# A change to a kernel

A Trainium2 kernel in raw Bass. Each change is traced through the code before it is run; then its result is given, and at the end why.

## The inputs

From the reference program:

~~~python
D_MODEL = 2048
BATCH = 1
SEQ = 256
DEPTH = 1
D_CONV = 512
N_CONV_GROUPS = 4
D_ATT = 1024
N_HEADS = 8
HEAD_DIM = 128
D_CFM = 512
N_CFM_GROUPS = 4
D_MIX = D_CONV + D_ATT + D_CFM
D_IN = 3 * D_CONV + 3 * D_ATT + 2 * D_CFM
SHORT_CONV_W = 3
CFM_CONV_W = 31
MOBA_BLOCK = 256
MOBA_TOPK = 3
Q_CHUNK = 64
N_GROUPS = 4
EXPERTS_PER_GROUP = 8
N_EXPERTS = N_GROUPS * EXPERTS_PER_GROUP
TOPK_IN_GROUP = 2
D_EXPERT = 512
ROW_BLOCK = 128
EPS = 1e-6
NEG = -1e30
kernel_name = 'hymba_parallel_conv_moba_conformer_hmoe'
_drawn_inputs = setup_inputs
def setup_inputs(seed: int = 0) -> dict:
    key = jax.random.key(seed)
    ks = jax.random.split(key, 20)
    L, D = DEPTH, D_MODEL
    def nrm(k, shape, scale):
        return jax.random.normal(k, shape, jnp.float32) * scale
    return {
        'x': nrm(ks[0], (BATCH, SEQ, D), 1.0),
        'norm1_g': 1.0 + nrm(ks[1], (L, D), 0.01),
        'w_in': nrm(ks[2], (L, D, D_IN), D ** -0.5),
        'conv_a_w': nrm(ks[3], (L, SHORT_CONV_W, D_CONV), SHORT_CONV_W ** -0.5),
        'conv_c_w': nrm(ks[4], (L, CFM_CONV_W, D_CFM), CFM_CONV_W ** -0.5),
        'conv_c_b': nrm(ks[5], (L, D_CFM), 0.01),
        'ln_c_g': 1.0 + nrm(ks[6], (L, D_CFM), 0.01),
        'ln_c_b': nrm(ks[7], (L, D_CFM), 0.01),
        'w_out': nrm(ks[8], (L, D_MIX, D), D_MIX ** -0.5),
        'norm2_g': 1.0 + nrm(ks[9], (L, D), 0.01),
        'router_g_w': nrm(ks[10], (L, D, N_GROUPS), D ** -0.5),
        'router_g_b': nrm(ks[11], (L, N_GROUPS), 0.01),
        'router_e_w': nrm(ks[12], (L, D, N_EXPERTS), D ** -0.5),
        'router_e_b': nrm(ks[13], (L, N_EXPERTS), 0.01),
        'w_gate': nrm(ks[14], (L, N_EXPERTS, D, D_EXPERT), D ** -0.5),
        'w_up': nrm(ks[15], (L, N_EXPERTS, D, D_EXPERT), D ** -0.5),
        'w_down': nrm(ks[16], (L, N_EXPERTS, D_EXPERT, D), D_EXPERT ** -0.5),
        'final_g': 1.0 + nrm(ks[17], (D,), 0.01),
    }
def setup_inputs(seed=0):
    import zlib
    import numpy as np
    out = dict(_drawn_inputs(seed))
    spreads = {}
    factors = {'norm1_g': 2.909,
     'conv_c_b': 3.441,
     'ln_c_g': 14.004,
     'ln_c_b': 49.054,
     'norm2_g': 3.218,
     'router_g_b': 8.883,
     'router_e_b': 19.693,
     'final_g': 180.779}
    for name, (base, spread) in spreads.items():
        noise = np.random.default_rng([zlib.crc32(name.encode()), seed]).standard_normal(out[name].shape)
        drawn = base * np.exp(spread * noise) if base else spread * noise
        out[name] = __import__('jax').numpy.asarray(drawn.astype(out[name].dtype))
    for name, factor in factors.items():
        out[name] = (out[name] * factor).astype(out[name].dtype)
    return out
~~~

## The kernel

This version passes the check below. Parts that the changes do not touch are left out, as marked.

~~~python
from contextlib import ExitStack
import concourse.bass as bass
from concourse import mybir
ALU = mybir.AluOpType
ACT = mybir.ActivationFunctionType
AX = mybir.AxisListType
F32 = mybir.dt.float32
F32R = mybir.dt.float32r
I32 = mybir.dt.int32
U32 = mybir.dt.uint32
P = 128
S = 256
T = S // P
D = 2048
C = D // P
NB = 512
J = NB // P
# ... lines 18 to 21 left out
E = GROUPS * PER_GROUP
SLOTS = 2 * S
W_ROWS = 64
OVER = SLOTS // W_ROWS - 1
HD = D // 2
# ... lines 27 to 29 left out
CW = C * NB // STAGES
MASKED = -3.0e33
COL_BG, COL_CG, COL_XV, COL_Q, COL_K, COL_V, COL_A, COL_GATE = 0, 512, 1024, 1536, 2560, 3584, 4608, 5120
FIRST_BLOCKS = [COL_A, COL_GATE, COL_CG, COL_XV, COL_BG]
N_FIRST = len(FIRST_BLOCKS)
# ... lines 35 to 48 stand in the diff
        def sem(name):
            return ctx.enter_context(nc.semaphore(name))
        x_tok = sb("x_tok", [P, T, D])
# ... lines 52 to 56 left out
        pick = sb("pick", [P, T, SLOTS], F32R)
        chosen = sb("chosen", [P, 3, T, E])
        starts = sb("starts", [P, E + OVER + 1])
        counts = sb("counts", [P, E + OVER])
# ... lines 61 to 67 left out
        ring = [sb(f"ring{k}", [P, PIECE]) for k in range(PIECES)]
        spare = sb("spare", [P, 2 * CW])
        ZC = S + TAPS_A - 1
# ... lines 71 to 78 left out
        zone_u = sb("zone_u", [P, max(Z0 + J * ZC, (C + 1) * SLOTS)])
        def u3(at, a_, b_, pat="p (a b) -> p a b"):
# ... lines 81 to 83 left out
        h_tok_c = zone_u[:, 0:T * D].rearrange("p (t k c) -> p t c k", t=T, c=C)
        h2T = u3(T * D, C, S)
        par = zone_u[0:N_PAR, T * D:T * D + NB]
        rg = zone_u[:, T * D + NB:T * D + NB + C * GROUPS]
        re = zone_u[:, T * D + 2 * NB:T * D + 2 * NB + C * E]
        qT, kT = u3(Q0, HALF_HEADS, S), u3(K0, HALF_HEADS, S)
        v_tok = u3(V0, T, NB)
        cvT, tmpT = u3(CV0, J, S), u3(TMP0, J, S)
        sqT = u3(TMP0, J, S)
        hcT, zT = u3(HC0, J, HCW), u3(Z0, J, ZC)
        logits = u3(TMP0, HALF_HEADS, SOFT)
        x_sorted = u3(0, C, SLOTS)
# ... lines 96 to 101 stand in the diff
        before = sb("before", [P, P])
        g1 = sb("g1", [P, C])
        g2 = sb("g2", [P, C])
        rbias = sb("rbias", [GROUPS + E, 1])
        small = sb("small", [P, 72])
        lg = sb("lg", [P, T, GROUPS + E])
        r4 = sb("r4", [P, 4, T, GROUPS])
        r8 = sb("r8", [P, 6, T, PER_GROUP])
        sq_parts = r8[:, 5, :, 0:D // NB]
# ... lines 111 to 127 stand in the diff
        silu_g = sb("silu_g", [P, NB])
        hidden = sb("hidden", [W_ROWS, NB])
        final_w = sb("final_w", [P, D])
# ... lines 131 to 133 left out
        bank = [ctx.enter_context(nc.psum_tensor(f"bank{i}", [P, NB], F32)) for i in range(8)]
# ... lines 135 to 139 left out
        lo_made = sem("lo_made")
        used = sem("used")
        consts = sem("consts")
# ... lines 143 to 175 left out
        y_act = sem("y_act")
# ... lines 177 to 204 left out
        tables_ready = sem("tables_ready")
        piece_loaded = [sem(f"piece_loaded{k}") for k in range(PIECES)]
        in_used = sem("in_used")
        down_used = sem("down_used")
        win_ready = sem("win_ready")
        silu_done = sem("silu_done")
        hidden_ready = sem("hidden_ready")
        turn_started = sem("turn_started")
# ... lines 213 to 227 stand in the diff
        def col(i, n=1):
            return small[:, i:i + n]
        SS, MS, RT_, RSTD = col(0, 2), col(2, 2), col(4, 2), col(6, 2)
        NMAX, ESUM, ERCP, MAX = (small[:, 8 * i:8 * i + 8] for i in range(1, 5))
        GM, GS, GR, PGRP, KM4 = (col(20 + 2 * i, 2) for i in range(5))
        EM, ES, ER, Q1, Q2, KM8 = (col(30 + 2 * i, 2) for i in range(6))
# ... lines 234 to 243 stand in the diff
        def chunk(n):
            return n + 1
        def columns(w, c0):
            return [w[:, m * CM:(m + 1) * CM, bass.ds(c0, NB)] for m in range(STAGES)]
# ... lines 248 to 255 stand in the diff
                    sp.wait_ge(lo_made, chunk(4 * b + (m - 4)))
                dst = stage[m][:, :]
                if len(src.shape) == 3:
                    dst = dst.rearrange("p (c n) -> p c n", c=CM)
                sp.dma_start(dst, src).then_inc(w_loaded[m], 16)
        def split_hi(act, b, br, m):
            act.wait_ge(w_loaded[m], b * 16 + 16)
            if not (isinstance(b, int) and 4 * b + m < PARTS):
                act.wait_ge(used, chunk(4 * b + (m - PARTS)))
            nc.scalar.activation(w_hi[(br + m) % PARTS][:, :], stage[m][:, :], ACT.Copy).then_inc(hi_made, 1)
        def split_lo(dve, b, br, m):
            i = (br + m) % PARTS
            dve.wait_ge(hi_made, chunk(4 * b + m))
            nc.vector.tensor_tensor(w_lo[i][:, :], stage[m][:, :], w_hi[i][:, :].bitcast(F32),
# ... lines 270 to 278 stand in the diff
            for t in range(T):
                sp.dma_start(x_tok[:, t, :], a["x"][0, t * P:(t + 1) * P, :]).then_inc(x_loaded[t], 16)
            for row, src in ((R_WA, a["conv_a_w"][0]), (R_WC, a["conv_c_w"][0]), (R_CB, a["conv_c_b"]),
                             (R_LG, a["ln_c_g"]), (R_LB, a["ln_c_b"])):
                sp.dma_start(par[row:row + src.shape[0], :], src).then_inc(par_loaded, 16)
            sp.dma_start(g1[:, :], a["norm1_g"][0].rearrange("(p c) -> p c", c=C)).then_inc(par_loaded, 16)
            for n, c0 in enumerate(FIRST_BLOCKS):
                load(sp, n, columns(w_in, c0))
                if n == 0:
                    sp.dma_start(g2[:, :], a["norm2_g"][0].rearrange("(p c) -> p c", c=C)).then_inc(router_loaded, 16)
                    sp.dma_start(rg[:, :], a["router_g_w"][0].rearrange("(p c) g -> p (c g)", c=C)).then_inc(router_loaded, 16)
                    sp.dma_start(re[:, :], a["router_e_w"][0].rearrange("(p c) g -> p (c g)", c=C)).then_inc(router_loaded, 16)
                    sp.dma_start(rbias[0:GROUPS, :], a["router_g_b"].rearrange("o g -> g o")).then_inc(router_loaded, 16)
                    sp.dma_start(rbias[GROUPS:, :], a["router_e_b"].rearrange("o g -> g o")).then_inc(router_loaded, 16)
            with sp.Fori(0, N_HALVES) as f:
                for m, c0 in enumerate((COL_Q, COL_K, COL_V)):
# ... lines 295 to 332 stand in the diff
                with sp.Fori(E, E + OVER) as t:
                    e = sp.value_load(over_i[0:1, bass.ds(t - E, 1)], min_val=0, max_val=E - 1)
                    load_expert(t, e)
            for t in range(T):
                for i, half in enumerate(FINAL_HALVES):
                    sp.wait_ge(fin_ready, 2 * t + i + 1)
                    sp.dma_start(out[t * P:(t + 1) * P, half], x_tok[:, t, half]).then_inc(stored, 16)
            sp.wait_ge(stored, 16 * 2 * T)
        @block.gpsimd
        def _(pool):
            step = [0]
            def link(ins):
# ... lines 345 to 351 stand in the diff
            pool.affine_select(out=ident[:, :], in_=ident[:, :], compare_op=ALU.not_equal, fill=1.0,
                               base=0, pattern=[[-1, P]], channel_multiplier=1).then_inc(consts, 1)
            pool.iota(bias_d[:, 0:P], pattern=[[1, P]], base=0, channel_multiplier=-1,
                      allow_small_or_imprecise_dtypes=True)
            link(pool.iota(bias_d[:, P:3 * P], pattern=[[1, 2 * P]], base=-P, channel_multiplier=-1,
                           allow_small_or_imprecise_dtypes=True))
            pool.affine_select(out=bias_d[:, 0:P], in_=bias_d[:, 0:P], compare_op=ALU.is_ge, fill=MASKED,
                               base=0, pattern=[[-1, P]], channel_multiplier=1).then_inc(consts, 1)
            pool.affine_select(out=bias_d[:, P:3 * P], in_=bias_d[:, P:3 * P], compare_op=ALU.is_ge, fill=MASKED,
                               base=P, pattern=[[-1, 2 * P]], channel_multiplier=1).then_inc(consts, 1)
            link(pool.memset(before[:, :], 1.0))
            pool.affine_select(out=before[:, :], in_=before[:, :], compare_op=ALU.is_ge, fill=0.0,
# ... lines 364 to 371 stand in the diff
            pool.tensor_copy(rw[:, :, 0:GROUPS], rg.rearrange("p (c g) -> p c g", c=C)).then_inc(rw_ready, 1)
            pool.tensor_copy(rw[:, :, GROUPS:], re.rearrange("p (c g) -> p c g", c=C)).then_inc(rw_ready, 1)
            pool.wait_ge(rw_ready, 2)
# ... lines 375 to 405 stand in the diff
            def link(ins):
                step[0] += 1
                ins.then_inc(act_step, 1)
                act.wait_ge(act_step, step[0])
# ... lines 410 to 412 left out
            for t in range(T):
                act.wait_ge(x_loaded[t], 16)
                nc.scalar.activation(h_tok[:, t, :], x_tok[:, t, :], ACT.Square, accum_out=SS[:, t:t + 1]).then_inc(sum_sq, 1)
# ... lines 416 to 434 left out
            def a_out():
                act.wait_ge(pads, 2)
                act.wait_ge(used, chunk(3))
                for j in range(J):
                    nc.scalar.activation(hcT[:, j, TAPS_C - 1:HCW], bank[j][:, 0:S], ACT.Copy).then_inc(proj_act, 1)
            def gate_out():
                act.wait_ge(used, chunk(7))
                for j in range(J):
                    nc.scalar.activation(tmpT[:, j, :], bank[4 + j][:, 0:S], ACT.Sigmoid).then_inc(proj_act, 1)
            def cg_out():
                act.wait_ge(used, chunk(11))
                for j in range(J):
                    nc.scalar.activation(zT[:, j, TAPS_A - 1:ZC], bank[j][:, 0:S], ACT.Copy).then_inc(proj_act, 1)
# ... lines 448 to 451 left out
            for j in range(J):
                act.wait_ge(y_f32, j + 1)
                nc.scalar.activation(yT_hi[:, j, :], tmpT[:, j, :], ACT.Copy).then_inc(y_hi_made, 1)
            with act.Fori(0, N_HALVES) as f:
# ... lines 456 to 460 left out
                act.wait_ge(used, chunk(4 * b0 + 3))
                for j in range(J):
                    nc.scalar.activation(qT[:, j, :], bank[4 + j][:, 0:S], ACT.Copy, scale=float(P) ** -0.5).then_inc(proj_act, 1)
# ... lines 464 to 472 left out
                for h in range(HALF_HEADS):
                    act.wait_ge(neg_max, g + (h + 1))
                    for lo, hi, i in ((0, P, 2 * h), (P, 3 * P, 2 * h + 1)):
                        nc.scalar.activation(logits[:, h, lo:hi], logits[:, h, lo:hi], ACT.Exp, bias=NMAX[:, i:i + 1],
                                             accum_out=ESUM[:, i:i + 1]).then_inc(exps, 1)
                split_hi(act, b0 + 3, nb, 0)
                split_hi(act, b0 + 3, nb, 1)
                act.wait_ge(used, chunk(4 * b0 + 11))
                for t in range(T):
                    nc.scalar.activation(v_tok[:, t, :], bank[4 + t][:, :], ACT.Copy).then_inc(proj_act, 1)
                for h in range(HALF_HEADS):
                    act.wait_ge(probs_turned, g + (h + 1))
                    nc.scalar.activation(logits[:, h, :], bank[TURN_BANK[h]][:, 0:SOFT], ACT.Copy).then_inc(probsT_ready, 1)
                for h in range(HALF_HEADS):
                    act.wait_ge(att_out, g + (h + 1))
                    nc.scalar.activation(yT_hi[:, bass.ds(g + (J + h), 1), :].rearrange("p a s -> p (a s)"),
                                         bank[OUT_BANK[h]][:, 0:S], ACT.Copy).then_inc(y_hi_made, 1)
                split_hi(act, b0 + 3, nb, 2)
            for j in range(J):
                act.wait_ge(ln_centred, j + 1)
                nc.scalar.activation(sqT[:, j, :], cvT[:, j, :], ACT.Square).then_inc(ln_square, 1)
# ... lines 494 to 500 left out
            for j in range(J):
                act.wait_ge(ln_out, j + 1)
                nc.scalar.activation(yT_hi[:, 3 * J + j, :], cvT[:, j, :], ACT.Copy).then_inc(y_hi_made, 1)
            nc.scalar.activation(warm[:, :], warm[:, :], ACT.Sqrt)
            def squares(b):
                for t in range(T):
                    act.wait_ge(mixed_added, 2 * b + t + 1)
                    nc.scalar.activation(zone_u[:, (2 * b + t) * NB:(2 * b + t + 1) * NB], x_tok[:, t, b * NB:(b + 1) * NB],
                                         ACT.Square, accum_out=sq_parts[:, t, b:b + 1]).then_inc(sq_made, 1)
# ... lines 510 to 521 left out
            for t in range(T):
                act.wait_ge(h_ready, T + t + 1)
                act.wait_ge(used, chunk(4 * MOE_BLOCK0 - 1))
                nc.scalar.activation(h2_hi[:, t, :], h_tok[:, t, :], ACT.Copy).then_inc(h2_hi_made, 1)
# ... lines 526 to 530 left out
            nc.scalar.activation(cntT, bank[5][0:E, 0:P], ACT.Copy).then_inc(cnt_copied, 1)
            for c in range(1, C, 2):
                act.wait_ge(sorted_done, c + 1)
                nc.scalar.activation(x_sorted[:, c, :], bank[c % 4][:, :], ACT.Copy,
                                     scale=g2[:, c:c + 1]).then_inc(sorted_act, 1)
# ... lines 536 to 579 stand in the diff
            def link(ins):
                step[0] += 1
                ins.then_inc(dve_step, 1)
                dve.wait_ge(dve_step, step[0])
            V = nc.vector
            def rstd_of(n):
                dve.wait_ge(sum_sq, 2 * n)
                V.tensor_scalar(MS, SS, 1.0 / D, EPS, ALU.mult, ALU.add).then_inc(mean_sq, 1)
                dve.wait_ge(root, n)
                link(V.reciprocal(RSTD, RT_))
            dve.sem_inc(att_copied, HALF_HEADS)
            rstd_of(1)
            for t in range(T):
                V.tensor_scalar(h_tok[:, t, :], x_tok[:, t, :], RSTD[:, t:t + 1], None, ALU.mult).then_inc(h_ready, 1)
# ... lines 594 to 609 left out
            def gated(m):
# ... lines 611 to 617 left out
                for j in range(J):
                    V.tensor_scalar(cvT[:, j, :], hcT[:, j, 0:S], parT[:, j, R_WC:R_WC + 1],
                                    parT[:, j, R_CB:R_CB + 1], ALU.mult, ALU.add).then_inc(conv_tap, 1)
            def taps(first, last):
                with dve.Fori(first, last) as i:
                    for j in range(J):
                        dve.wait_ge(conv_tap, i * J + (j + 1 - J))
                        V.scalar_tensor_tensor(cvT[:, j, :], hcT[:, j, bass.ds(i, S)], parT[:, j, bass.ds(i + R_WC, 1)],
                                               cvT[:, j, :], ALU.mult, ALU.add).then_inc(conv_tap, 1)
# ... lines 627 to 631 left out
            def xv_out(m):
                if m == 1:
                    dve.wait_ge(used, chunk(4 * 3 + 3))
# ... lines 635 to 662 left out
            with dve.Fori(0, N_HALVES) as f:
# ... lines 664 to 701 left out
                for h in range(HALF_HEADS):
                    dve.wait_ge(y_hi_made, g + (J + h + 1))
                    at = bass.ds(g + (J + h), 1)
# ... lines 705 to 725 left out
            def add_mixed(b):
                dve.wait_ge(used, chunk(4 * (OUT_BLOCK0 + b) + 3))
                for t in range(T):
                    at = x_tok[:, t, b * NB:(b + 1) * NB]
# ... lines 730 to 745 left out
            V.tensor_scalar(logitsT, bank[5][0:GROUPS + E, 0:S], rbias[:, 0:1], None, ALU.add).then_inc(lt_copied, 1)
# ... lines 747 to 752 left out
            V.tensor_tensor(r4[:, 0], lgrp, spread(GM, GROUPS), ALU.subtract).then_inc(rt_in, 1)
# ... lines 754 to 770 left out
            V.tensor_tensor(r8[:, 0], r8[:, 2], spread(EM, PER_GROUP), ALU.subtract).then_inc(rt_in, 1)
# ... lines 772 to 791 left out
            V.tensor_tensor(chosen[:, 2], chosen[:, 0], chosen[:, 1], ALU.add).then_inc(chosen_ready, 1)
            for t in range(T):
                dve.wait_ge(h2_hi_made, t + 1)
                V.tensor_tensor(h2_lo[:, t, :], h_tok[:, t, :], h2_hi[:, t, :].bitcast(F32),
                                ALU.subtract).then_inc(h2_lo_made, 1)
            dve.wait_ge(pos_done, 1)
            posv = bank[4][:, 128:128 + T * E].rearrange("p (t e) -> p t e", t=T)
            for k in range(2):
                link(V.tensor_tensor(r32[:, k], chosen[:, k], posv, ALU.mult))
                link(V.tensor_reduce(SLOT[:, k * T:(k + 1) * T], r32[:, k], AX.X, ALU.add))
            dve.wait_ge(consts, CONSTS + 1)
            for t in range(T):
# ... lines 804 to 825 stand in the diff
                link(V.tensor_copy(start, starts[:, 0:E]))
                for i in range(OVER):
                    link(V.scalar_tensor_tensor(mask, left, float(W_ROWS), ramp[:, :], ALU.is_gt, ALU.mult))
                    link(V.tensor_reduce(KOV[:, i:i + 1], mask, AX.X, ALU.max))
                    link(V.tensor_scalar(mask, ramp[:, :], KOV[:, i:i + 1], None, ALU.is_equal))
                    V.scalar_tensor_tensor(start, mask, float(W_ROWS), start, ALU.mult, ALU.add)
                    link(V.scalar_tensor_tensor(left, mask, -float(W_ROWS), left, ALU.mult, ALU.add))
                    link(V.tensor_tensor(now, mask, start, ALU.mult))
# ... lines 834 to 876 stand in the diff
                                           ALU.mult, ALU.mult).then_inc(fin_ready, 1)
        @block.tensor
        def _(pe):
            M = nc.tensor
# ... lines 881 to 896 left out
            pe.wait_ge(consts, FIRST_CONSTS)
# ... lines 898 to 903 left out
            def parts(b, br, m):
                pe.wait_ge(lo_made, chunk(4 * b + m))
# ... lines 906 to 911 left out
            def channels(b, br, banks, before_chunk=None):
                for m in range(STAGES):
# ... lines 914 to 916 left out
                    for j in range(J):
                        for i in range(CM):
                            c, at = m * CM + i, slice(i * NB + j * P, i * NB + (j + 1) * P)
# ... lines 920 to 922 left out
            def rows(b, br, banks, left_hi, left_lo, before_chunk=None):
                for m in range(STAGES):
# ... lines 925 to 927 left out
                    for i in range(CM):
                        c, at = m * CM + i, slice(i * NB, (i + 1) * NB)
# ... lines 930 to 941 left out
            with pe.Fori(0, N_HALVES) as f:
# ... lines 943 to 965 left out
                for h in range(HALF_HEADS):
# ... lines 967 to 970 left out
                    M.matmul(dst[:, P:S], v_tok[:, 1, hd], logits[:, h, 2 * P:SOFT], start=False, stop=True).then_inc(att_out, 1)
# ... lines 972 to 990 left out
            pe.wait_ge(mixed_added, 2 * (D // NB))
# ... lines 992 to 1005 left out
            pe.wait_ge(consts, CONSTS)
# ... lines 1007 to 1017 left out
            for t in range(T):
                ins = M.matmul(bank[4][:, 224:224 + E], ones[:, :], chosen[:, 2, t, :], start=(t == 0), stop=(t == T - 1))
# ... lines 1020 to 1022 left out
            for c in range(C):
                if c >= 4:
                    pe.wait_ge(sorted_act if c % 2 else sorted_dve, (c - 4) // 2 + 1)
                for t in range(T):
                    M.matmul(bank[c % 4][:, :], h2_hi_c[:, t, c, :], pick[:, t, :], start=(t == 0), stop=False)
                    ins = M.matmul(bank[c % 4][:, :], h2_lo_c[:, t, c, :], pick[:, t, :], start=False, stop=(t == T - 1))
# ... lines 1029 to 1072 stand in the diff
    import numpy as np
    import concourse.bacc as bacc
    from concourse.bass_utils import run_bass_kernel_spmd
    nc = bacc.Bacc("TRN2", target_bir_lowering=False, num_devices=1)
    arrays, aps = {}, {}
    for name in _INS:
        arr = np.ascontiguousarray(inputs[name])
# ... lines 1080 to 1086 stand in the diff
~~~

## The check

Each version is built for the chip and then run in the instruction-level simulator with its race detector on. The run must end, and the outputs must be finite and agree with the reference within bounds. A version can fail by a data race, a semaphore race, a deadlock, NaN or inf, wrong values, a read of memory that it has not written, or a refusal by the build. The simulator fills memory that was never written with NaN and refuses most reads of bytes that still belong to an earlier tile. The race detector takes semaphore waits and drains, with what follows from them, as order. Queue order serves between TensorE's matmuls and transposes, except in the row-tile case below; on another engine it does not order a compute instruction's write after an earlier compute instruction's read, whatever the distance. It also counts as data races, when nothing orders them, two engines on one PSUM bank and 32-partition quadrant, reads included; two matmuls from different row tiles of one tiling mode into one bank and quadrant; and two Pool instructions in which different Q7 cores both read or both write the same 16 partitions, the cores being counted from each operand's start partition. A wait on an engine's compute instruction covers its earlier compute instructions. Most reads of SBUF or PSUM bytes last written under another tensor's name are refused, padding included.

## Change 1, to the kernel above

~~~diff
--- before.py
+++ after.py
@@ -35,14 +35,16 @@
 N_HALVES = N_HEADS // HALF_HEADS
 OUT_BLOCK0 = N_FIRST + 3 * N_HALVES
 MOE_BLOCK0 = OUT_BLOCK0 + D // NB
-PIECES = 6
-PIECE = C * NB // 2
+QUARTERS = 4
+PIECES = 2 * QUARTERS + J
+PIECE = C * NB // QUARTERS
+RETURNS = 2 * (D // NB)
 assert MOE_BLOCK0 % 3 == 0 and PARTS == 3 and C % STAGES == 0
 R_WA, R_WC = 0, TAPS_A
 R_CB = R_WC + TAPS_C
 R_LG, R_LB = R_CB + 1, R_CB + 2
 N_PAR = R_LB + 1
-def hybrid_moe_program(nc, a, out, y_sorted):
+def hybrid_moe_program(nc, a, out):
     with ExitStack() as ctx:
         def sb(name, shape, dt=F32):
             return ctx.enter_context(nc.sbuf_tensor(name, shape, dt))
@@ -96,6 +98,9 @@
         x_sorted_pad = zone_u[:, C * SLOTS:C * SLOTS + P]
         win = spare[:, 0:C * W_ROWS].rearrange("p (c n) -> p c n", c=C)
         hiddenT = spare[:, C * W_ROWS:C * W_ROWS + J * W_ROWS]
+        GA0 = C * W_ROWS + J * W_ROWS
+        gates_now = spare[:, GA0:GA0 + T * P].rearrange("p (t r) -> p t r", t=T)
+        gatesT = spare[:, GA0 + T * P:GA0 + 2 * T * P]
         ident = sb("ident", [P, P])
         warm = sb("warm", [1, 1])
         ones = sb("ones", [P, P])
@@ -111,17 +116,15 @@
         r32 = sb("r32", [P, 4, T, E])
         logitsT = zone_u[0:GROUPS + E, C * SLOTS + 2 * P:C * SLOTS + 2 * P + S]
         cntT = zone_u[0:E, C * SLOTS + P:C * SLOTS + 2 * P]
-        row_of = sb("row_of", [P, E + OVER])
+        rank = sb("rank", [P, T, E + OVER])
+        gate_of = sb("gate_of", [P, T, E + OVER])
+        pos = sb("pos", [P, T, E])
+        sq_final = sb("sq_final", [P, T, D // NB])
         ramp = sb("ramp", [P, E])
         iota_row = sb("iota_row", [P, SLOTS])
-        iota_p = sb("iota_p", [P, 1])
+        iota_win = sb("iota_win", [P, 2 * W_ROWS])
         start_i = sb("start_i", [1, E + OVER + 1], I32)
-        count_i = sb("count_i", [1, E + OVER], I32)
         over_i = sb("over_i", [1, 2 * OVER], I32)
-        row_i = sb("row_i", [P, E + OVER], I32)
-        row_now = sb("row_now", [P, 1], I32)
-        row_p = sb("row_p", [P, 3])
-        slot_i = sb("slot_i", [P, 2 * T], I32)
         with ExitStack() as mixers:
             y_hi, y_lo = (mixers.enter_context(nc.sbuf_tensor(n, [P, C * S], F32R)) for n in ("y_hi", "y_lo"))
         y_rows = sb("y_rows", [P, HD])
@@ -213,15 +216,15 @@
         hidden_turned = sem("hidden_turned")
         hiddenT_ready = sem("hiddenT_ready")
         y_dve = sem("y_dve")
-        row_ready = sem("row_ready")
-        y_stored = sem("y_stored")
-        store_started = sem("store_started")
-        rows_free = sem("rows_free")
         fg_loaded = sem("fg_loaded")
-        slot_ready = sem("slot_ready")
-        gathered = [[sem(f"gathered{k}_{t}") for t in range(T)] for k in range(2)]
+        gates_made = sem("gates_made")
+        gates_turned = sem("gates_turned")
+        gatesT_ready = sem("gatesT_ready")
+        scattered = sem("scattered")
+        returned = sem("returned")
+        fin_squared = sem("fin_squared")
+        crowd_step = sem("crowd_step")
         fin_ms = sem("fin_ms")
-        fin_added = sem("fin_added")
         fin_root = sem("fin_root")
         fin_ready = sem("fin_ready")
         stored = sem("stored")
@@ -234,10 +237,9 @@
         GATE1, GATE2, TOP = col(42, 2), col(44, 2), col(46, 2)
         SLOT = small[:, 48:52]
         KOV, NONE = small[:, 52:52 + OVER], small[:, 52 + OVER:52 + 2 * OVER]
-        ROW_Q, ROW_H, ROW_2 = (row_p[:, i:i + 1] for i in range(3))
         UPPER = slice(W_ROWS, 2 * W_ROWS)
         FINAL_HALVES = (slice(0, D // 2), slice(D // 2, D))
-        FIRST_CONSTS, CONSTS = 2, 7
+        FIRST_CONSTS, CONSTS = 2, 6
         w_in = a["w_in"][0].rearrange("(p c) n -> p c n", c=C)
         w_out = a["w_out"][0].rearrange("(c p) n -> p c n", p=P)
         CM = C // STAGES
@@ -248,8 +250,8 @@
         def expert_pieces(e):
             gate, up, down = (a[n][0][bass.ds(e, 1)].rearrange("e (p x) n -> p (e x n)", p=P)
                               for n in ("w_gate", "w_up", "w_down"))
-            first, second = slice(0, PIECE), slice(PIECE, 2 * PIECE)
-            return [gate[:, first], up[:, first], gate[:, second], up[:, second], down[:, first], down[:, second]]
+            quarter = [slice(q * PIECE, (q + 1) * PIECE) for q in range(QUARTERS)]
+            return [w[:, at] for at in quarter for w in (gate, up)] + [down[:, at] for at in quarter]
         def load(sp, b, chunks):
             for m, src in enumerate(chunks):
                 if not (isinstance(b, int) and b == 0):
@@ -270,9 +272,8 @@
                                     ALU.subtract).then_inc(lo_made, 1)
         def x_sorted_from(first):
             return zone_u[:, bass.ds(first, C * SLOTS)].rearrange("p (c n) -> p c n", c=C)[:, :, 0:W_ROWS]
-        def gathered_rows(k, t):
-            return ring[k][:, t * D:(t + 1) * D]
         SCORE_BANK, TURN_BANK, OUT_BANK = (6, 7, 0, 1), (2, 3, 6, 7), (4, 5, 0, 1)
+        BACK_BANK, LAST_BANK, BACK_ORDER = (1, 3, 6, 7), (0, 2, 4, 5), (0, 2, 1, 3)
         block = ctx.enter_context(nc.Block())
         @block.sync
         def _(sp):
@@ -295,38 +296,31 @@
                     load(sp, f * 3 + (N_FIRST + m), columns(w_in, f * NB + c0))
             def load_piece(k, src):
                 sp.dma_start(ring[k][:, :], src).then_inc(piece_loaded[k], 16)
-            def load_even_pieces(t, e):
-                pieces = expert_pieces(e)
-                sp.wait_ge(in_used, 2 * t - 1)
-                load_piece(0, pieces[0])
-                sp.wait_ge(in_used, 2 * t)
-                load_piece(2, pieces[2])
-                sp.wait_ge(down_used, 2 * t - 1)
-                load_piece(4, pieces[4])
             first_pieces = expert_pieces(0)
             for b in range(D // NB):
                 load(sp, OUT_BLOCK0 + b, columns(w_out, b * NB))
                 if b == 1:
                     sp.wait_ge(used, chunk(4 * OUT_BLOCK0 - 1))
-                    load_piece(0, first_pieces[0])
-                    load_piece(1, first_pieces[1])
-            sp.wait_ge(lo_made, chunk(4 * MOE_BLOCK0 - 1))
-            load_piece(2, first_pieces[2])
-            load_piece(3, first_pieces[3])
+                    for k in range(4):
+                        load_piece(k, first_pieces[k])
+            for k in range(4, 8):
+                sp.wait_ge(lo_made, chunk(4 * (MOE_BLOCK0 - 1) + k - 4))
+                load_piece(k, first_pieces[k])
             sp.wait_ge(used, chunk(4 * MOE_BLOCK0 - 1))
-            load_piece(4, first_pieces[4])
-            load_piece(5, first_pieces[5])
+            for k in range(8, PIECES):
+                load_piece(k, first_pieces[k])
             sp.wait_ge(sorted_done, C)
             sp.dma_start(final_w[:, :], a["final_g"].rearrange("(o d) -> o d", o=1).broadcast_to([P, D])).then_inc(fg_loaded, 16)
             def load_expert(t, e):
                 for k, src in enumerate(expert_pieces(e)):
-                    if k in (0, 2):
-                        sp.wait_ge(in_used, 2 * t + (k // 2 - 1))
-                    if k >= 4:
-                        sp.wait_ge(down_used, 2 * t + (k - 5))
+                    if k < 2 * QUARTERS:
+                        if k % 2 == 0:
+                            sp.wait_ge(in_used, QUARTERS * t + (k // 2 + 1 - QUARTERS))
+                    else:
+                        sp.wait_ge(down_used, J * t + (k - 2 * QUARTERS + 1 - J))
                     load_piece(k, src)
             with sp.Fori(1, E) as e:
-                load_even_pieces(e, e)
+                load_expert(e, e)
             sp.wait_ge(tables_ready, 1)
             flag = sp.value_load(over_i[0:1, OVER:OVER + 1], min_val=0, max_val=E)
             with sp.If(flag > 0):
@@ -345,7 +339,6 @@
                 step[0] += 1
                 ins.then_inc(pool_step, 1)
                 pool.wait_ge(pool_step, step[0])
-            pool.sem_inc(rows_free, 1)
             pool.memset(warm[:, :], 1.0).then_inc(warm_set, 1)
             pool.memset(ones[:, :], 1.0).then_inc(consts, 1)
             link(pool.memset(ident[:, :], 0.0))
@@ -364,8 +357,8 @@
                                base=-1, pattern=[[1, P]], channel_multiplier=-1).then_inc(consts, 1)
             pool.iota(ramp[:, :], pattern=[[-1, E]], base=E, channel_multiplier=0,
                       allow_small_or_imprecise_dtypes=True).then_inc(consts, 1)
-            pool.iota(iota_p[:, :], pattern=[[1, 1]], base=0, channel_multiplier=1,
-                      allow_small_or_imprecise_dtypes=True).then_inc(consts, 1)
+            pool.iota(iota_win[:, :], pattern=[[0, 2], [1, W_ROWS]], base=0, channel_multiplier=0,
+                      allow_small_or_imprecise_dtypes=True)
             pool.iota(iota_row[:, :], pattern=[[1, SLOTS]], base=0, channel_multiplier=0,
                       allow_small_or_imprecise_dtypes=True).then_inc(consts, 1)
             pool.wait_ge(router_loaded, 16 * 5)
@@ -375,31 +368,6 @@
             pool.wait_ge(turned, C // 2)
             pool.memset(zT[:, :, 0:TAPS_A - 1], 0.0).then_inc(pads, 1)
             pool.memset(hcT[:, :, 0:TAPS_C - 1], 0.0).then_inc(pads, 1)
-            halves = y_sorted.rearrange("s (h d) -> (s h) d", h=2)
-            def store_rows(t):
-                pool.wait_ge(y_act, t + 2)
-                pool.wait_ge(y_dve, t + 2)
-                pool.wait_ge(row_ready, t + 1)
-                pool.sem_inc(store_started, 1)
-                pool.indirect_dma_start(
-                    out=halves, out_offset=bass.IndirectOffsetOnAxis(ap=row_now[:, 0:1], axis=0),
-                    in_=y_rows[:, :], in_offset=None, bounds_check=2 * SLOTS - 1,
-                    oob_is_err=False).then_inc(y_stored, 16)
-                pool.wait_ge(y_stored, 16 * t + 16)
-                pool.sem_inc(rows_free, 1)
-            with pool.Fori(0, E) as e:
-                store_rows(e)
-            pool.wait_ge(tables_ready, 1)
-            flag = pool.value_load(over_i[0:1, OVER:OVER + 1], min_val=0, max_val=E)
-            with pool.If(flag > 0):
-                with pool.Fori(E, E + OVER) as t:
-                    store_rows(t)
-            for t in range(T):
-                for k in range(2):
-                    pool.indirect_dma_start(
-                        out=gathered_rows(k, t), out_offset=None, in_=y_sorted,
-                        in_offset=bass.IndirectOffsetOnAxis(ap=slot_i[:, k * T + t:k * T + t + 1], axis=0),
-                        bounds_check=SLOTS - 1, oob_is_err=True).then_inc(gathered[k][t], 16)
         @block.scalar
         def _(act):
             step = [0]
@@ -536,44 +504,47 @@
             def window(t):
                 first = act.value_load(start_i[0:1, bass.ds(t, 1)], min_val=0, max_val=SLOTS)
                 nc.scalar.activation(win, x_sorted_from(first), ACT.Copy).then_inc(win_ready, 1)
-            def load_odd(k, t):
-                act.dma_start(ring[k][:, :], expert_pieces(t)[k]).then_inc(piece_loaded[k], 16)
-            def expert_act(t, loads_next):
-                if loads_next:
-                    act.wait_ge(in_used, 2 * t + 1)
-                    load_odd(1, t + 1)
-                act.wait_ge(in_used, 2 * t + 2)
-                if loads_next:
-                    load_odd(3, t + 1)
+            def expert_act(t):
+                act.wait_ge(in_used, QUARTERS * t + QUARTERS)
                 nc.scalar.activation(silu_g[UPPER, :], bank[0][0:W_ROWS, :], ACT.Silu).then_inc(silu_done, 1)
                 window(t + 1)
-                act.wait_ge(down_used, 2 * t + 2)
-                if loads_next:
-                    load_odd(5, t + 1)
-                act.wait_ge(rows_free, t + 1)
+                act.wait_ge(gates_turned, t + 1)
+                nc.scalar.activation(gatesT, bank[4][:, 0:T * P], ACT.Copy).then_inc(gatesT_ready, 1)
+                act.wait_ge(down_used, J * t + J)
+                if not (isinstance(t, int) and t == 0):
+                    act.wait_ge(scattered, RETURNS * t)
                 nc.scalar.activation(y_rows[:, 0:NB], bank[4][:, :], ACT.Copy).then_inc(y_act, 1)
-            act.sem_inc(y_act, 1)
             act.wait_ge(starts_ready, 1)
             act.wait_ge(sorted_act, C // 2)
             act.wait_ge(sorted_dve, C // 2)
             window(0)
-            expert_act(0, True)
+            expert_act(0)
             act.wait_ge(tables_ready, 1)
-            with act.Fori(1, E - 1) as e:
-                expert_act(e, True)
-            expert_act(E - 1, False)
+            flag = act.value_load(over_i[0:1, OVER:OVER + 1], min_val=0, max_val=E)
+            with act.Fori(1, E) as e:
+                expert_act(e)
             nc.scalar.activation(warm[:, :], warm[:, :], ACT.Sqrt)
-            flag = act.value_load(over_i[0:1, OVER:OVER + 1], min_val=0, max_val=E)
             with act.If(flag > 0):
                 with act.Fori(E, E + OVER) as t:
-                    expert_act(t, False)
+                    expert_act(t)
                 nc.scalar.activation(warm[:, :], warm[:, :], ACT.Sqrt)
-            for t in range(T):
-                act.wait_ge(fin_added, t + 1)
-                nc.scalar.activation(zone_u[:, t * D:(t + 1) * D], x_tok[:, t, :], ACT.Square,
-                                     accum_out=SS[:, t:t + 1]).then_inc(fin_root, 1)
+                act.wait_ge(returned, RETURNS * (E + OVER) + RETURNS // 2)
+            def final_squares(t, i):
+                n = BACK_ORDER[i]
+                act.wait_ge(returned, RETURNS * (E - 1) + RETURNS // 2 + t * (D // NB) + i + 1)
+                nc.scalar.activation(zone_u[:, (4 * t + n) * NB:(4 * t + n + 1) * NB], x_tok[:, t, n * NB:(n + 1) * NB],
+                                     ACT.Square, accum_out=sq_final[:, t, n:n + 1]).then_inc(fin_squared, 1)
+            def final_root(t):
                 act.wait_ge(fin_ms, t + 1)
                 nc.scalar.activation(RT_[:, t:t + 1], MS[:, t:t + 1], ACT.Sqrt).then_inc(fin_root, 1)
+            for n in range(D // NB):
+                final_squares(0, n)
+            final_squares(1, 0)
+            final_squares(1, 1)
+            final_root(0)
+            final_squares(1, 2)
+            final_squares(1, 3)
+            final_root(1)
         @block.vector
         def _(dve):
             step = [0]
@@ -804,22 +775,21 @@
                 link(V.tensor_scalar(pick[:, t, :], iota_row[:, :], SLOT[:, t:t + 1], None, ALU.is_equal))
                 V.scalar_tensor_tensor(pick[:, t, :], iota_row[:, :], SLOT[:, T + t:T + t + 1], pick[:, t, :].bitcast(F32), ALU.is_equal,
                                        ALU.add).then_inc(pick_ready, 1)
-            link(V.tensor_copy(slot_i[:, :], SLOT))
             link(V.memset(starts[:, E + OVER:], 0.0))
             link(V.tensor_copy(starts[:, 0:E], bank[4][:, 192:192 + E]))
             link(V.tensor_copy(counts[:, 0:E], bank[4][:, 224:224 + E]))
             V.memset(x_sorted_pad, 0.0)
             V.tensor_copy(start_i[:, 0:E], starts[0:1, 0:E]).then_inc(starts_ready, 1)
-            link(V.tensor_scalar(ROW_H, iota_p[:, 0:1], float(W_ROWS), None, ALU.is_ge))
-            link(V.scalar_tensor_tensor(ROW_Q, ROW_H, -float(W_ROWS), iota_p[:, 0:1], ALU.mult, ALU.add))
-            link(V.scalar_tensor_tensor(ROW_2, ROW_Q, 2.0, ROW_H, ALU.mult, ALU.add))
+            V.tensor_copy(pos[:, :, :], posv)
+            for t in range(T):
+                V.tensor_tensor(rank[:, t, 0:E], posv[:, t, :], starts[:, 0:E], ALU.subtract)
+                link(V.tensor_scalar(gate_of[:, t, 0:E], chosen[:, 0, t, :], GATE1[:, t:t + 1], None, ALU.mult))
+            for t in range(T):
+                V.scalar_tensor_tensor(gate_of[:, t, 0:E], chosen[:, 1, t, :], GATE2[:, t:t + 1], gate_of[:, t, 0:E],
+                                       ALU.mult, ALU.add)
             for c in range(0, C, 2):
                 dve.wait_ge(sorted_done, c + 1)
                 V.tensor_scalar(x_sorted[:, c, :], bank[c % 4][:, :], g2[:, c:c + 1], None, ALU.mult).then_inc(sorted_dve, 1)
-            def row_table(at):
-                link(V.tensor_scalar(row_of[:, at], counts[:, at], ROW_Q, float(8 * SLOTS), ALU.is_le, ALU.mult))
-                link(V.scalar_tensor_tensor(row_of[:, at], starts[:, at], 2.0, row_of[:, at], ALU.mult, ALU.add))
-                link(V.tensor_scalar(row_i[:, at], row_of[:, at], ROW_2, None, ALU.add))
             def crowded_tables():
                 left, start, mask, now = (over[:, i, :] for i in range(4))
                 V.tensor_copy(left, counts[:, 0:E])
@@ -834,43 +804,76 @@
                     link(V.tensor_reduce(starts[:, E + i:E + i + 1], now, AX.X, ALU.add))
                     link(V.tensor_tensor(now, mask, left, ALU.mult))
                     link(V.tensor_reduce(counts[:, E + i:E + i + 1], now, AX.X, ALU.add))
-                row_table(slice(E, E + OVER))
                 V.tensor_copy(start_i[:, E:], starts[0:1, E:])
                 link(V.tensor_scalar(NONE, KOV, -1.0, float(E), ALU.mult, ALU.add))
                 link(V.tensor_scalar(NONE, NONE, float(E - 1), None, ALU.min))
                 link(V.tensor_copy(over_i[:, 0:OVER], NONE[0:1, :]))
                 link(V.tensor_copy(over_i[:, OVER:2 * OVER], KOV[0:1, :]))
                 V.engine_nop().then_inc(tables_ready, 1)
-            def expert_dve(t):
+            def made_gates(t):
+                if not (isinstance(t, int) and t == 0):
+                    dve.wait_ge(gates_turned, t)
+                for h in range(T):
+                    V.tensor_scalar(gates_now[:, h, :], iota_win[:, :], rank[:, h, bass.ds(t, 1)], gate_of[:, h, bass.ds(t, 1)],
+                                    ALU.is_equal, ALU.mult).then_inc(gates_made, 1)
+            def return_rows(t, h, banks):
+                for i, n in enumerate(BACK_ORDER):
+                    dve.wait_ge(scattered, RETURNS * t + (4 * h + i + 1))
+                    at = x_tok[:, h, n * NB:(n + 1) * NB]
+                    V.tensor_tensor(at, at, bank[banks[n]][:, :], ALU.add).then_inc(returned, 1)
+            def hidden_rows(t):
                 dve.wait_ge(silu_done, t + 1)
                 V.tensor_tensor(hidden[:, :], silu_g[UPPER, :], bank[0][UPPER, :], ALU.mult).then_inc(hidden_ready, 1)
                 dve.wait_ge(hidden_turned, t + 1)
                 V.tensor_copy(hiddenT, bank[2][:, 0:J * W_ROWS]).then_inc(hiddenT_ready, 1)
-                dve.wait_ge(rows_free, t + 1)
-                V.tensor_copy(row_now[:, :], row_i[:, bass.ds(t, 1)]).then_inc(row_ready, 1)
-                dve.wait_ge(down_used, 2 * t + 2)
+            def upper_rows(t):
+                dve.wait_ge(down_used, J * t + J)
+                if not (isinstance(t, int) and t == 0):
+                    dve.wait_ge(scattered, RETURNS * t)
                 V.tensor_copy(y_rows[:, NB:HD], bank[5][:, :]).then_inc(y_dve, 1)
-            dve.sem_inc(y_dve, 1)
-            row_table(slice(0, E))
+            dve.sem_inc(returned, RETURNS // 2)
+            made_gates(0)
             crowded_tables()
-            with dve.Fori(0, E) as e:
-                expert_dve(e)
+            hidden_rows(0)
+            upper_rows(0)
             flag = dve.value_load(over_i[0:1, OVER:OVER + 1], min_val=0, max_val=E)
+            with dve.Fori(1, E) as e:
+                made_gates(e)
+                return_rows(e - 1, 0, BACK_BANK)
+                hidden_rows(e)
+                return_rows(e - 1, 1, BACK_BANK)
+                upper_rows(e)
+            return_rows(E - 1, 0, BACK_BANK)
+            return_rows(E - 1, 1, LAST_BANK)
+            crowd_steps = [0]
+            def crowd_link(ins):
+                crowd_steps[0] += 1
+                ins.then_inc(crowd_step, 1)
+                dve.wait_ge(crowd_step, crowd_steps[0])
             with dve.If(flag > 0):
+                mask, now, kept = r32[:, 0, 0, :], r32[:, 1, :, :], r32[:, 2, 0, 0:2 * T]
+                for i in range(OVER):
+                    crowd_link(V.tensor_scalar(mask, ramp[:, :], KOV[:, i:i + 1], None, ALU.is_equal))
+                    every = mask.unsqueeze(1).broadcast_to([P, T, E])
+                    crowd_link(V.tensor_tensor(now, pos[:, :, :], every, ALU.mult))
+                    crowd_link(V.tensor_reduce(kept[:, 0:T], now, AX.X, ALU.add))
+                    V.tensor_scalar(rank[:, :, E + i], kept[:, 0:T], starts[:, E + i:E + i + 1], None, ALU.subtract)
+                    crowd_link(V.tensor_tensor(now, gate_of[:, :, 0:E], every, ALU.mult))
+                    crowd_link(V.tensor_reduce(gate_of[:, :, E + i], now, AX.X, ALU.add))
                 with dve.Fori(E, E + OVER) as t:
-                    expert_dve(t)
-            for t in range(T):
-                dve.wait_ge(gathered[0][t], 16)
-                link(V.scalar_tensor_tensor(x_tok[:, t, :], gathered_rows(0, t), GATE1[:, t:t + 1],
-                                            x_tok[:, t, :], ALU.mult, ALU.add))
-                dve.wait_ge(gathered[1][t], 16)
-                V.scalar_tensor_tensor(x_tok[:, t, :], gathered_rows(1, t), GATE2[:, t:t + 1],
-                                       x_tok[:, t, :], ALU.mult, ALU.add).then_inc(fin_added, 1)
+                    made_gates(t)
+                    hidden_rows(t)
+                    upper_rows(t)
+                    return_rows(t, 0, BACK_BANK)
+                    return_rows(t, 1, BACK_BANK)
             dve.wait_ge(fg_loaded, 16)
-            for t in range(T):
-                dve.wait_ge(fin_root, 2 * t + 1)
+            def final_mean(t):
+                dve.wait_ge(fin_squared, (D // NB) * (t + 1))
+                link(V.tensor_reduce(SS[:, t:t + 1], sq_final[:, t, :], AX.X, ALU.add))
                 V.tensor_scalar(MS[:, t:t + 1], SS[:, t:t + 1], 1.0 / D, EPS, ALU.mult, ALU.add).then_inc(fin_ms, 1)
-                dve.wait_ge(fin_root, 2 * t + 2)
+            for t in range(T):
+                final_mean(t)
+                dve.wait_ge(fin_root, t + 1)
                 link(V.reciprocal(RSTD[:, t:t + 1], RT_[:, t:t + 1]))
                 for half in FINAL_HALVES:
                     V.scalar_tensor_tensor(x_tok[:, t, half], x_tok[:, t, half], RSTD[:, t:t + 1], final_w[:, half],
@@ -1029,44 +1032,89 @@
                 ins.then_inc(sorted_done, 1)
             pe.wait_ge(sorted_act, C // 2)
             pe.wait_ge(sorted_dve, C // 2)
-            def expert_pe(t):
-                pe.wait_ge(win_ready, t + 1)
-                for half in range(2):
-                    pe.wait_ge(piece_loaded[2 * half], 16 * t + 16)
-                    pe.wait_ge(piece_loaded[2 * half + 1], 16 * t + 16)
-                    for i in range(C // 2):
-                        c, at = half * (C // 2) + i, slice(i * NB, (i + 1) * NB)
-                        M.matmul(bank[0][0:W_ROWS, :], win[:, c, :], ring[2 * half][:, at], start=(c == 0), stop=(c == C - 1))
-                        ins = M.matmul(bank[0][UPPER, :], win[:, c, :], ring[2 * half + 1][:, at],
-                                       start=(c == 0), stop=(c == C - 1))
-                    ins.then_inc(in_used, 1)
+            def gate_up(t, q):
+                for k in (2 * q, 2 * q + 1):
+                    pe.wait_ge(piece_loaded[k], 16 * t + 16)
+                for i in range(C // QUARTERS):
+                    c, at = q * (C // QUARTERS) + i, slice(i * NB, (i + 1) * NB)
+                    M.matmul(bank[0][0:W_ROWS, :], win[:, c, :], ring[2 * q][:, at], start=(c == 0), stop=(c == C - 1))
+                    ins = M.matmul(bank[0][UPPER, :], win[:, c, :], ring[2 * q + 1][:, at], start=(c == 0), stop=(c == C - 1))
+                ins.then_inc(in_used, 1)
+            def turn_gates(t):
+                pe.wait_ge(gates_made, T * t + T)
+                if not (isinstance(t, int) and t == 0):
+                    pe.wait_ge(y_act, t)
+                for h in range(T):
+                    ins = M.transpose(bank[4][:, h * P:(h + 1) * P], gates_now[:, h, :], ident[:, :])
+                ins.then_inc(gates_turned, 1)
+            def turn_hidden(t):
                 pe.wait_ge(hidden_ready, t + 1)
                 pe.sem_inc(turn_started, 1)
                 for j in range(J):
                     ins = M.transpose(bank[2][:, j * W_ROWS:(j + 1) * W_ROWS],
                                       hidden[:, :].rearrange("p (k j) -> p j k", j=J)[:, j, :], ident[0:W_ROWS, 0:W_ROWS])
                 ins.then_inc(hidden_turned, 1)
+            def down(t):
+                pe.wait_ge(gatesT_ready, t + 1)
                 pe.wait_ge(hiddenT_ready, t + 1)
+                if not (isinstance(t, int) and t == 0):
+                    pe.wait_ge(y_dve, t)
+                for j in range(J):
+                    pe.wait_ge(piece_loaded[2 * QUARTERS + j], 16 * t + 16)
+                    for n in range(2):
+                        for upper in range(2):
+                            at = (2 * upper + n) * NB
+                            ins = M.matmul(bank[4 + n][upper * W_ROWS:(upper + 1) * W_ROWS, :],
+                                           hiddenT[:, j * W_ROWS:(j + 1) * W_ROWS], ring[2 * QUARTERS + j][:, at:at + NB],
+                                           start=(j == 0), stop=(j == J - 1))
+                    ins.then_inc(down_used, 1)
+            def scatter(t, h, banks):
+                pe.wait_ge(gatesT_ready, t + 1)
                 pe.wait_ge(y_act, t + 1)
                 pe.wait_ge(y_dve, t + 1)
-                for half in range(2):
-                    pe.wait_ge(piece_loaded[4 + half], 16 * t + 16)
-                    for i in range(J // 2):
-                        j = half * (J // 2) + i
-                        for n in range(2):
-                            for upper in range(2):
-                                at = i * D + (2 * upper + n) * NB
-                                ins = M.matmul(bank[4 + n][upper * W_ROWS:(upper + 1) * W_ROWS, :],
-                                               hiddenT[:, j * W_ROWS:(j + 1) * W_ROWS], ring[4 + half][:, at:at + NB],
-                                               start=(j == 0), stop=(j == J - 1))
-                    ins.then_inc(down_used, 1)
-            with pe.Fori(0, E) as e:
-                expert_pe(e)
+                for n in BACK_ORDER:
+                    rows_at = UPPER if n >= 2 else slice(0, W_ROWS)
+                    at = (n % 2) * NB
+                    M.matmul(bank[banks[n]][:, :], gatesT[rows_at, h * P:(h + 1) * P], y_rows[rows_at, at:at + NB],
+                             start=True, stop=True).then_inc(scattered, 1)
+            def banks_free(t, h):
+                pe.wait_ge(returned, RETURNS * t + (4 * h + RETURNS // 2))
+            pe.wait_ge(win_ready, 1)
+            for q in range(QUARTERS):
+                gate_up(0, q)
+            turn_gates(0)
+            turn_hidden(0)
+            down(0)
             pe.wait_ge(tables_ready, 1)
             flag = pe.value_load(over_i[0:1, OVER:OVER + 1], min_val=0, max_val=E)
+            with pe.Fori(1, E) as e:
+                pe.wait_ge(win_ready, e + 1)
+                gate_up(e, 0)
+                gate_up(e, 1)
+                banks_free(e - 1, 0)
+                scatter(e - 1, 0, BACK_BANK)
+                gate_up(e, 2)
+                gate_up(e, 3)
+                banks_free(e - 1, 1)
+                scatter(e - 1, 1, BACK_BANK)
+                turn_gates(e)
+                turn_hidden(e)
+                down(e)
+            banks_free(E - 1, 0)
+            scatter(E - 1, 0, BACK_BANK)
+            scatter(E - 1, 1, LAST_BANK)
             with pe.If(flag > 0):
                 with pe.Fori(E, E + OVER) as t:
-                    expert_pe(t)
+                    pe.wait_ge(win_ready, t + 1)
+                    banks_free(t, 0)
+                    for q in range(QUARTERS):
+                        gate_up(t, q)
+                    turn_gates(t)
+                    turn_hidden(t)
+                    down(t)
+                    for h in range(T):
+                        banks_free(t, h)
+                        scatter(t, h, BACK_BANK)
 _INS = ["x", "norm1_g", "w_in", "conv_a_w", "conv_c_w", "conv_c_b", "ln_c_g", "ln_c_b", "w_out", "norm2_g",
         "router_g_w", "router_g_b", "router_e_w", "router_e_b", "w_gate", "w_up", "w_down", "final_g"]
 def kernel(**inputs):
@@ -1080,7 +1128,6 @@
         arrays[f"in_{name}"] = arr
         aps[name] = nc.dram_tensor(f"in_{name}", arr.shape, mybir.dt.from_np(arr.dtype), kind="ExternalInput").ap()
     out = nc.dram_tensor("out", (1, S, D), F32, kind="ExternalOutput").ap()
-    y_sorted = nc.dram_tensor("y_sorted", (SLOTS, D), F32, kind="Internal").ap()
-    hybrid_moe_program(nc, aps, out[0], y_sorted)
+    hybrid_moe_program(nc, aps, out[0])
     result = run_bass_kernel_spmd(nc, [arrays], core_ids=[0])
     return result.results[0]["out"]
~~~

### Trace

1. Hunks in order.
- Constants: 12 pieces of 2048 columns replace 6 of 4096; RETURNS = 8.
- `spare`: `gates_now` and `gatesT` at columns 1280 to 1791.
- Tables: row tables go; `rank`, `gate_of`, `pos`, `sq_final`, `iota_win` come.
- Semaphores: `gates_made`, `gates_turned`, `gatesT_ready`, `scattered`, `returned`, `fin_squared`, `crowd_step`; CONSTS 7 to 6.
- `expert_pieces`; sync loads every piece.
- Pool: `iota_p` becomes `iota_win`; indirect DMAs removed.
- Scalar: `gatesT` copy, all experts in one loop, per-block squares.
- Vector: gate tables, `made_gates`, `return_rows`, crowded tables, final mean.
- Tensor: `gate_up`, `turn_gates`, `down`, `scatter`; banks 0 to 7.
- Host: `y_sorted` removed.

2. Pieces. `(p x) n` gives 16 channels of 512 per partition, so quarter q holds channels 4q to 4q+3, matching `c = q * (C // QUARTERS) + i`. A down quarter is one 2048-wide row j, matching `at = (2 * upper + n) * NB`. The list alternates gate and up, so pieces 2q and 2q+1 fit. For t=1, k=0 the wait is in_used >= 1, for k=6 it is 4, and k=8 waits down_used >= 1; for t=31, k=6, it is 124, exactly `gate_up(30, 3)`. No piece is overwritten early, and `piece_loaded[k]` has one load in flight.

3. First loads. Does `load_piece(4..7)` after `lo_made >= chunk(4 * (MOE_BLOCK0 - 1) + k - 4)` reach live staging bytes? The placement of `stage` is left out. In columns, old pieces 2 and 3 cover what new 4 to 7 cover; the wait is per chunk m of the last block, and lo_made follows both readers of stage[m]. The printed lines show no conflict.

4. Constants. Pool increments: ones, ident, two for bias_d, before, ramp, iota_row: 7. Vector waits CONSTS + 1 = 7. `iota_win` has no increment but precedes iota_row, whose wait covers it. Tensor's wait for 6 includes `before` at 5. These agree.

5. Gate tables. Is `gate_of` finished when `made_gates(0)` reads it, though its last write has no link? Between them vector waits `sorted_done` up to 15; tensor at c=4 waits `sorted_dve` >= 1, a later vector instruction. So vector's wait for 5 covers the write. `rank` writes precede a linked instruction each. `posv` is one PSUM input per instruction, legal, and is still whole, because bank 4 is rewritten only by `turn_gates(0)` after gates_made.

6. Meaning. `rank` is slot minus expert start, `iota_win` repeats 0..63 twice, and `gate_of` is zero for unchosen tokens. The transposed gate stands on partitions r and r+64. `y_rows` holds columns 0..1023 below and 1024..2047 above; n>=2 uses UPPER and `at = (n % 2) * NB`. Each token gets gate times its row. Rows past an expert's count meet zero gates and finite values.

7. Banks across row tiles. Scatter contracts 64 partitions, lower for n=0,1 and upper for n=2,3. Do two row tiles meet in a bank? BACK_BANK gives n=0 to 1, n=1 to 3, n=2 to 6, n=3 to 7, all distinct. Repeats are held by `banks_free`: with the initial 4, t=0 h=0 needs 4, h=1 needs 8, t=1 h=0 needs 12, t=31 h=1 needs 256. Each count means the preceding four adds are done.
LAST_BANK 0, 2, 4, 5 has no `banks_free`. Bank 0's readers are covered by hidden_ready and y_act, bank 2 by hiddenT_ready, banks 4 and 5 by y_act and y_dve. In the crowded branch `banks_free(32, 0)` needs 260 = 4 + 256, before gate_up touches bank 0.

8. Bank 4 within an expert. turn_gates waits `y_act >= t`; scalar copies after gates_turned; down waits gatesT_ready; scalar's `y_rows` copy waits down_used 4t+4. Each change of owner is ordered. The Trainium skill says two engines on one PSUM bank and quadrant collide, and no pair is left unordered here.

9. SBUF reuse. `gatesT(t)` is written after gates_turned t+1, which follows `scatter(t-1, 1)` on tensor. `y_rows` is written after scattered >= 8t, all scatters of earlier experts. `gates_now` waits gates_turned >= t. `hidden`, `hiddenT`, `silu_g` and `win` keep hidden_turned, hidden_ready and in_used. All have a semaphore path.

10. Deadlock, trip e=1. Tensor does gate_up 0,1, then needs y_act 1 and y_dve 1 (given at t=0), scatters four to scattered 4. Vector, past `made_gates(1)` (gates_turned 1), adds, returned 8. Tensor does gate_up 2,3, passes banks_free(0,1)=8, scatters, turns gates, needs hidden_ready 2. Vector gets silu_done 2 from scalar after in_used 8; scalar needed scattered only later. Vector's hiddenT needs hidden_turned 2, which follows; scalar copies gatesT after gates_turned 2, and down proceeds. Vector's `upper_rows(1)` needs down_used 8 and scattered 8. The trip closes; e=31 is the same plus constants. Crowded trips run without overlap and close likewise.

11. x_tok accumulation. Is the add for expert e ordered after e-1's on the same bytes? The later add waits `scattered`, and that scatter waited `returned` past the earlier add. Ordered by semaphore.

12. Crowded tables. Every dependent pair is crowd-linked; the unlinked `rank` write reads `kept`, rewritten only after two later links. An unused slot has KOV 0, never equal to ramp (1..32), so its gate is zero.

13. Final. `final_squares(0, 0)` waits 8*31+4+1 = 253, the first add of expert 31; its write to zone_u follows scalar's own `window(32)` read, since that add depends on y_act 32, issued after the window. When crowded, scalar first waits 316 = 4 + 8*39. final_mean waits fin_squared 4 then 8; x_tok is overwritten only after final_root, which follows that tile's squares on scalar. The reduce into SS is linked.

14. Forecast. The net SBUF growth is about 1 KiB, and semaphores grow by three. The riskiest new access is `scatter(E - 1, 1, LAST_BANK)` without a banks_free; its y_act and y_dve waits, with the hiddenT_ready passed in down, close it. The remaining doubt is the unseen placement of `stage` under ring[4..7]. A pass is expected.

Verdict before the run: it passes the check (chance of passing: 83 in 100).

### Result

The version passed the check. It also gave the right result on a Trainium2 chip.

## Why change 1 passed

A near version failed with a data race:

~~~text
PsumBankConflict: PSUM bank conflict (core 0): PE WRITE(bank2) and the earlier Activation READ(bank2) both use PSUM bank 2, partitions 0-31, and nothing orders them: the earlier instruction is Activation instruction #196 and engine PE is only synchronized with Activation instructions through #194.
Prior Instruction I-904 : ACT Activation wait:S[gates_turned]>=1 out=[dt.float32@spare_set+1536:[[4096, 128], [1, 256]]] in=[dt.float32@bank2_set+256:[[512, 128], [1, 256]], 0, 1, 0] func=ActivationFunctionType.Copy  update:S[gatesT_ready]++1
[cut]
~~~

From that version to this one (the hunks that bear on the fault; 2 others are left out):

~~~diff
--- before.py
+++ after.py
@@ -509,5 +510,5 @@
                 window(t + 1)
                 act.wait_ge(gates_turned, t + 1)
-                nc.scalar.activation(gatesT, bank[2][:, J * W_ROWS:J * W_ROWS + T * P], ACT.Copy).then_inc(gatesT_ready, 1)
+                nc.scalar.activation(gatesT, bank[4][:, 0:T * P], ACT.Copy).then_inc(gatesT_ready, 1)
                 act.wait_ge(down_used, J * t + J)
                 if not (isinstance(t, int) and t == 0):
@@ -1037,10 +1043,12 @@
             def turn_gates(t):
                 pe.wait_ge(gates_made, T * t + T)
+                if not (isinstance(t, int) and t == 0):
+                    pe.wait_ge(y_act, t)
                 for h in range(T):
-                    at = J * W_ROWS + h * P
-                    ins = M.transpose(bank[2][:, at:at + P], gates_now[:, h, :], ident[:, :])
+                    ins = M.transpose(bank[4][:, h * P:(h + 1) * P], gates_now[:, h, :], ident[:, :])
                 ins.then_inc(gates_turned, 1)
             def turn_hidden(t):
                 pe.wait_ge(hidden_ready, t + 1)
+                pe.sem_inc(turn_started, 1)
                 for j in range(J):
                     ins = M.transpose(bank[2][:, j * W_ROWS:(j + 1) * W_ROWS],
@@ -1048,7 +1056,7 @@
                 ins.then_inc(hidden_turned, 1)
             def down(t):
+                pe.wait_ge(gatesT_ready, t + 1)
                 pe.wait_ge(hiddenT_ready, t + 1)
                 if not (isinstance(t, int) and t == 0):
-                    pe.wait_ge(y_act, t)
                     pe.wait_ge(y_dve, t)
                 for j in range(J):
~~~

The easiest place to break is the PSUM bank that receives the transposed gates, since tensor, scalar and vector all pass through it. In this version `turn_gates` writes bank 4 after `pe.wait_ge(y_act, t)` (for t > 0; at t=0 `gates_made` orders it after vector's reads of `posv`). Scalar copies it out after `gates_turned`. `down(t)`, the next tensor writer of bank 4, first runs `pe.wait_ge(gatesT_ready, t + 1)`. Scalar's `y_rows` copy then waits for `down_used`.

In the near version the gates went into bank 2 at column 256. The message's read at `bank2_set+256`, waiting `gates_turned>=1`, is the t=0 `gatesT` copy. The tensor write it met is likely a `turn_hidden(0)` transpose into bank 2 (the printed part of the message does not name it). That write waits only for `hidden_ready`, which follows `silu_done`, a scalar instruction issued before the copy, so the copy stayed unordered. The columns differ, but the bank and quadrant are shared.

The deciding rule is in the check's text, the message and the Trainium skill's PSUM page: two engines on one bank and 32-partition quadrant need an order, whatever the address. The skill page gives it as a hardware error on trn2. The chip result shown for this version is correct.

The trace in hindsight. Step 8 decided it: it orders every handover of bank 4 within an expert, including "down waits gatesT_ready".

Step 1 is false in "all experts in one loop": scalar runs `expert_act(0)` before its loop `act.Fori(1, E)`.

Step 7 is false in "t=31 h=1 needs 256": no such wait is made. The last calls in the main path are `banks_free(30, 1)` at 248 and `banks_free(E - 1, 0)` at 252; the same step says two sentences on that LAST_BANK has no `banks_free`.

Step 11 is false for the last tile in "that scatter waited `returned`": `scatter(E - 1, 1, LAST_BANK)` does not, but the earlier 252 already covers every add of expert 30.

Step 12 is false in "rewritten only after two later links": four crowd links intervene.

Step 3 rested on left-out lines; the pass settles, for the simulator, its doubt about `stage` under the ring.

To carry over. When a change sends a new transpose or copy through a PSUM bank, list every engine's next access to that bank and quadrant, other columns included, and find the semaphore wait that orders each handover.
